# A change to a kernel

A Trainium2 kernel in raw Bass. Each change is traced through the code before it is run; then its result is given, and at the end why.

## The inputs

From the reference program:

~~~python
D_MODEL = 2048
BATCH = 1
SEQ = 256
DEPTH = 2
DEC_BATCH = 8
DEC_SEQ = 8
PAST_LEN = 2048
PAGE_SIZE = 128
N_MIXERS = 2
N_DELTA_LAYERS = (DEPTH + 1) // N_MIXERS
N_POOL_LAYERS = DEPTH // N_MIXERS
EXPAND = 2
D_INNER = EXPAND * D_MODEL
HEAD_DIM = 128
N_QK_HEADS = D_MODEL // HEAD_DIM
N_V_HEADS = D_INNER // HEAD_DIM
QK_DIM = N_QK_HEADS * HEAD_DIM
CONV_WIDTH = 4
CONV_DIM = 2 * QK_DIM + D_INNER
DELTA_IN_DIM = CONV_DIM + D_INNER + 2 * N_V_HEADS
CHUNK = 64
POOL_WINDOWS = (2, 4, 8, 16)
N_POOL_GROUPS = len(POOL_WINDOWS)
POOL_GROUP_DIM = D_INNER // N_POOL_GROUPS
POOL_BUF = max(POOL_WINDOWS) - 1
NORM_EPS = 1e-6
kernel_name = 'hybrid_gated_delta_pool_decoder_step'
_drawn_inputs = setup_inputs
def setup_inputs(seed: int = 0) -> dict:
    key = jax.random.key(seed)
    ks = jax.random.split(key, 20)
    f32 = jnp.float32
    nd, npl = N_DELTA_LAYERS, N_POOL_LAYERS
    dt = jnp.exp(jax.random.uniform(ks[7], (nd, N_V_HEADS), f32, np.log(1e-3), np.log(1e-1)))
    return {
        'x_prompt': jax.random.normal(ks[0], (BATCH, SEQ, D_MODEL), f32),
        'x_sample': jax.random.normal(ks[1], (DEC_BATCH, DEC_SEQ, D_MODEL), f32),
        'state_delta': 0.1 * jax.random.normal(ks[2], (nd, DEC_BATCH, N_V_HEADS, HEAD_DIM, HEAD_DIM), f32),
        'cache_conv': jax.random.normal(ks[3], (nd, DEC_BATCH, CONV_WIDTH - 1, CONV_DIM), f32),
        'cache_pool': jax.random.normal(ks[4], (npl, DEC_BATCH, POOL_BUF, D_INNER), f32),
        'norm_w': 1.0 + 0.02 * jax.random.normal(ks[5], (DEPTH, D_MODEL), f32),
        'final_norm_w': 1.0 + 0.02 * jax.random.normal(ks[6], (D_MODEL,), f32),
        'delta_w_in': jax.random.normal(ks[8], (nd, D_MODEL, DELTA_IN_DIM), f32) * D_MODEL ** -0.5,
        'delta_conv_w': jax.random.normal(ks[9], (nd, CONV_WIDTH, CONV_DIM), f32) * CONV_WIDTH ** -0.5,
        'delta_a_log': jnp.log(jax.random.uniform(ks[10], (nd, N_V_HEADS), f32, 1.0, 16.0)),
        'delta_dt_bias': dt + jnp.log(-jnp.expm1(-dt)),
        'delta_o_norm_w': 1.0 + 0.02 * jax.random.normal(ks[11], (nd, HEAD_DIM), f32),
        'delta_w_out': jax.random.normal(ks[12], (nd, D_INNER, D_MODEL), f32) * D_INNER ** -0.5,
        'pool_w_in': jax.random.normal(ks[13], (npl, D_MODEL, 2 * D_INNER), f32) * D_MODEL ** -0.5,
        'pool_w_group': jax.random.normal(ks[14], (npl, N_POOL_GROUPS, POOL_GROUP_DIM, POOL_GROUP_DIM), f32) * POOL_GROUP_DIM ** -0.5,
        'pool_scale': 1.0 + 0.02 * jax.random.normal(ks[15], (npl, D_INNER), f32),
        'pool_w_out': jax.random.normal(ks[16], (npl, D_INNER, D_MODEL), f32) * D_INNER ** -0.5,
    }
def setup_inputs(seed=0):
    import zlib
    import numpy as np
    out = dict(_drawn_inputs(seed))
    spreads = {}
    factors = {'final_norm_w': 2.789, 'delta_o_norm_w': 4.822, 'pool_scale': 6.801}
    for name, (base, spread) in spreads.items():
        noise = np.random.default_rng([zlib.crc32(name.encode()), seed]).standard_normal(out[name].shape)
        drawn = base * np.exp(spread * noise) if base else spread * noise
        out[name] = __import__('jax').numpy.asarray(drawn.astype(out[name].dtype))
    for name, factor in factors.items():
        out[name] = (out[name] * factor).astype(out[name].dtype)
    return out
~~~

## The kernel

This version passes the check below. Parts that the changes do not touch are left out, as marked.

~~~python
import concourse.bass as bass
from concourse import mybir
P = 128
NPT, NSEQ, SLEN = 256, 8, 8
T = NPT + NSEQ * SLEN
DM, DI = 2048, 4096
KT = DM // P
NH = DM // P
QKV = 2 * DM + DI
TAPS = 4
SW = SLEN + TAPS - 1
S_AT = NPT + TAPS - 1
# ... lines 13 to 21 left out
NEG = -1e30
LEVELS = 7
S_LEVELS = 3
# ... lines 25 to 31 left out
POOL = OUT_A + 64
OUT_B = POOL + 40 * NG
J_POOL = 16
J_OUT_B = J_POOL + 12 * NG
V_SCALE, V_O = 3 * KT, 5 * KT
GC, NBETA, HBETA, NBE, EGC, DEC = (5 * k for k in range(6))
EGL = 30
def build(nc, x_prompt, x_sample, state_delta, cache_conv, cache_pool, norm_w, final_norm_w, delta_w_in,
          delta_conv_w, delta_a_log, delta_dt_bias, delta_o_norm_w, delta_w_out, pool_w_in, pool_w_group,
          pool_scale, pool_w_out, y_prompt, y_sample, new_sd_p, new_cc_p, new_cp_p, new_sd_s, new_cc_s, new_cp_s):
    def place(at, name, shape, dt=F32):
        size = 1 if dt == U8 else 4
        for n in shape:
            size *= n
        t = nc.alloc_sbuf_tensor_at(name, [P] + list(shape), dt, offset=at[0])
        at[0] += (size + 31) // 32 * 32
        return t
# ... lines 49 to 59 left out
    level = place(m, "level", [LEVELS, P], U8)
# ... lines 61 to 64 left out
    table = place(m, "table", [NH, 50])
    small = place(m, "small", [64])
# ... lines 67 to 73 left out
    silu = place(a, "silu", [4, CV])
    convout = place(a, "convout", [4, CV])
    gate = place(a, "gate", [2, T])
# ... lines 77 to 83 stand in the diff
    xm = place(a, "xm", [5, P])
    ym = place(a, "ym", [5, P])
# ... lines 86 to 91 stand in the diff
    ud_s = place(a, "ud_s", [2, P])
    ud = place(a, "ud", [2, P])
    u_m = place(a, "u_m", [3, P])
    kq_in = place(a, "kq_in", [2, NSEQ * SLEN])
    ksqs = place(a, "ksqs", [2, P])
    o_m = amat
# ... lines 98 to 103 stand in the diff
    sq = place(g, "sq", [4, T])
    rb = place(g, "rb", [T])
    vrow = place(g, "vrow", [P])
    crow = place(g, "crow", [2, P])
    lv = place(g, "lv", [LEVELS, P])
# ... lines 109 to 143 left out
    ps = nc.alloc_psum_tensor("ps", [P, 8, 512], F32)
    D0, D1, D2, D3 = (ps[:, n, :] for n in (4, 5, 6, 7))
# ... lines 146 to 148 left out
    def E(name):
        if name not in sems:
            sems[name] = nc.alloc_semaphore(name)
        return sems[name]
# ... lines 153 to 158 left out
        for e in ENG:
            eng.wait_ge(E(f"{e}_round"), n)
    def blocks(v, n):
# ... lines 162 to 167 stand in the diff
    def sample_cols(n0, n1):
# ... lines 169 to 174 stand in the diff
        if not (isinstance(n, int) and n < 4):
            sp.wait_ge(E("w_hi"), n - 3)
            sp.wait_ge(E("w_lo"), n - 3)
        for dst, src in halves:
            sp.dma_start(dst, src).then_inc(E(f"w_landed{slot}"), 16)
    def one_block(slot, w3, k0, c1):
        dst = wraw[:, slot, :].rearrange("p (k c) -> p k c", k=PK)
        return ((dst[:, 0:2, :], w3[:, k0:k0 + 2, bass.ds(c1, 256)]),
                (dst[:, 2:4, :], w3[:, k0 + 2:k0 + 4, bass.ds(c1, 256)]))
# ... lines 184 to 202 left out
    with nc.Block() as block:
        @block.sync
        def _(sp):
# ... lines 206 to 233 left out
            def decays(d):
                sp.dma_start(dec[:].rearrange("p u c -> p (u c)"),
                             gc_dram.rearrange("r c -> (r c)")[bass.ds(d * (5 * P), 5 * P)].partition_broadcast(P)
                             ).then_inc(E("dec_landed"), 16)
# ... lines 238 to 251 left out
            def cache_store(i):
                sp.wait_ge(E("cc_out"), i + 1)
                s_rows, p_rows = new_cc_s[0].rearrange("b r c -> (b r) c"), new_cc_p[0, 0]
                for n0, n1, c0 in ((0, 1, i * P), (1, 2, i * P + DM), (2, 4, i * 256 + 2 * DM)):
                    v = cc_out[:, n0:n1, :].rearrange("p n c -> p (n c)")
                    sp.dma_start(s_rows[:, bass.ds(c0, (n1 - n0) * P)], v[0:24, :]).then_inc(E("cc_dma"), 16)
                    sp.dma_start(p_rows[:, bass.ds(c0, (n1 - n0) * P)], v[24:27, :]).then_inc(E("cc_dma"), 16)
# ... lines 259 to 267 left out
            sp.wait_ge(E("table"), 1)
# ... lines 269 to 274 left out
                head_piece(1, HEADS + 12, j)
            cache_store(0)
# ... lines 277 to 283 stand in the diff
                sp.wait_ge(E("cc_t"), i)
                cache_rows(i)
                for j in range(12):
# ... lines 287 to 290 left out
                    if j == 7:
                        sp.wait_ge(E("delta_out"), i * 48 - 32)
# ... lines 293 to 299 stand in the diff
                load(sp, OUT_A + j, j, one_block(j, w_out, PK * j, 0))
            cache_store(NH - 1)
            states_out(NH - 2)
            sp.wait_ge(E("delta_out"), 48 * (NH - 1) + 16)
            states_in(NH - 1)
            states_out(NH - 1)
        @block.gpsimd
        def _(pool):
            gp = nc.gpsimd
            for t in (ident, mask_p, tri_p, blk_s):
                gp.memset(t[:], 0.0 if t in (ident, mask_p) else 1.0).then_inc(E("consts"), 1)
            gp.memset(ones[:], 1.0).then_inc(E("consts"), 1)
            gp.memset(minushalf[:], -0.5).then_inc(E("consts"), 1)
            gp.memset(lv[:], 1.0).then_inc(E("consts"), 1)
            gp.memset(seqmask[:], 1.0).then_inc(E("consts"), 1)
            pool.wait_ge(E("consts"), 8)
            def keep_where(out, in_, base, pattern, cm, fill, op=ALU.is_ge):
                return gp.affine_select(out=out, in_=in_, compare_op=op, fill=fill, base=base, pattern=pattern,
                                        channel_multiplier=cm)
            NB = P // SLEN
            keep_where(ident[:], ident[:], 0, [[-1, P]], 1, 1.0, ALU.not_equal).then_inc(E("ident"), 1)
            keep_where(tri_p[:], tri_p[:], 0, [[1, P]], -1, 0.0).then_inc(E("consts"), 1)
            keep_where(blk_s[:], blk_s[:], 0, [[-SLEN, NB], [0, SLEN]], 1, 0.0).then_inc(E("consts"), 1)
            keep_where(mask_p[:], mask_p[:], 0, [[-1, P]], 1, NEG).then_inc(E("consts"), 1)
            pool.wait_ge(E("consts"), 11)
            keep_where(mask_s[:], mask_p[:], SLEN - 1, [[SLEN, NB], [0, SLEN]], -1, NEG).then_inc(E("consts"), 1)
            keep_where(tri_s[:], tri_p[:], 0, [[-SLEN, NB], [0, SLEN]], 1, 0.0).then_inc(E("consts"), 1)
            keep_where(blk_s[:], blk_s[:], SLEN - 1, [[SLEN, NB], [0, SLEN]], -1, 0.0).then_inc(E("consts"), 1)
            pool.wait_ge(E("ident"), 1)
            for h in range(2):
                gp.tensor_copy(shift[:, 64 * h:64 * h + 64], ident[:, 64:P]).then_inc(E("consts"), 1)
            pool.wait_ge(E("consts"), 16)
            for step, (base, pattern, cm) in enumerate(((0, [[-SLEN, NSEQ]], 1), (SLEN - 1, [[SLEN, NSEQ]], -1))):
                for h in range(2):
                    v = seqmask[64 * h:64 * h + 64, :]
                    keep_where(v, v, base, pattern, cm, 0.0).then_inc(E("consts"), 1)
# ... lines 336 to 358 stand in the diff
                    last = gp.tensor_tensor(xm[:, u, :], ident[:], ones[:], ALU.mult)
                last.then_inc(E("x_init"), 1)
                pool.wait_ge(E("sum_sb"), n)
                gp.tensor_tensor(small[:, 8:14], small[:, 0:6], minushalf[:, 0:6], ALU.pow).then_inc(E("rnorm"), 1)
                pool.wait_ge(E("rnorm"), n)
                pool.wait_ge(E("cur"), n)
                gp.tensor_tensor(small[:, 16:20].rearrange("p (v c) -> p v c", v=2),
# ... lines 366 to 379 stand in the diff
                pool.wait_ge(E("osum_sb"), n)
                gp.tensor_tensor(small[:, 32:37], small[:, 24:29], minushalf[:, 0:5], ALU.pow).then_inc(E("ro"), 1)
# ... lines 382 to 389 stand in the diff
            for k in range(0, KT, 2):
                act.wait_ge(E("tiles_t"), k + 1)
# ... lines 392 to 408 left out
            sc.activation(gvec[:, 0, :], gvec[:, 0, :], ACT.Exp).then_inc(E("g_act"), 1)
            act.wait_ge(E("graw"), 1)
            sc.activation(gt[:], graw[:, :, 0:32], ACT.Tanh, scale=0.5).then_inc(E("g_act"), 1)
# ... lines 412 to 414 left out
            sc.activation(ge[:], ge[:], ACT.Exp, scale=-1.0).then_inc(E("g_act"), 1)
            act.wait_ge(E("g_act"), 4)
            sc.activation(ge[:], ge[:], ACT.Ln, bias=1.0).then_inc(E("g_act"), 1)
# ... lines 418 to 426 left out
            sc.activation(table[:, :, EGL:EGL + 20], table[:, :, EGL:EGL + 20], ACT.Exp).then_inc(E("t_exp"), 1)
# ... lines 428 to 466 left out
            def cc_store(i):
# ... lines 468 to 470 left out
                sc.activation(cc_out[0:27, :, :], blocks(D3[0:27, :], 4), ACT.Copy).then_inc(E("cc_out"), 1)
            def halves(v, k):
                return v.rearrange("p (j h b) -> p j h b", h=2, b=1 << k)[:, :, 1, :]
            def copy_units(dst, name, samples):
                last = sc.activation(dst[:, 0:4, :], blocks(D0, 4), ACT.Copy)
                if samples:
                    last = sc.activation(dst[:, 4, :], D1[:, 0:P], ACT.Copy)
                last.then_inc(E(name), 1)
# ... lines 479 to 484 stand in the diff
                sc.activation(silu[:, 0:2, :], convout[:, 0:2, :], ACT.Tanh, scale=0.5).then_inc(E("th_qk"), 1)
                act.wait_ge(E("conv"), n * 16)
                sc.activation(silu[:, 2:4, :], convout[:, 2:4, :], ACT.Tanh, scale=0.5).then_inc(E("th_v"), 1)
                split(0)
                act.wait_ge(E("silu"), n)
                for q in range(2):
                    sc.activation(samp[:, q, :].rearrange("p (o b s) -> p o b s", o=2, b=NSEQ),
                                  sample_cols(q, q + 1).to_broadcast([P, 2, NSEQ, SLEN]), ACT.Copy)
# ... lines 493 to 496 left out
                for q, bank in ((1, D1), (0, D0)):
                    for u in range(3):
                        last = sc.activation(sq_tok[:, q, P * u:P * u + P], bank[:, P * u:P * u + P], ACT.Square,
                                             accum_out=small[:, 54 + 3 * q + u:55 + 3 * q + u])
# ... lines 501 to 503 left out
                sc.activation(gate[:], zraw[:], ACT.Tanh, scale=0.5).then_inc(E("z_tanh"), 1)
                split(2)
                act.wait_ge(E("kn_ps"), n)
                sc.activation(k_t[:], blocks(D3[:, 0:384], 3), ACT.Copy)
                sc.activation(kq_in[:, 0, :], D3[:, 256:320], ACT.Copy)
                sc.activation(kq_in[:, 1, :], samp[:, 0, 0:64], ACT.Copy).then_inc(E("k_t"), 1)
# ... lines 510 to 518 stand in the diff
                    if k < S_LEVELS:
                        last = sc.activation(halves(p1[:, 4, :], k), halves(D1[:, 0:P], k), ACT.Copy)
                    last.then_inc(E("p"), 1)
# ... lines 522 to 528 stand in the diff
                        act.wait_ge(E("ksqs_ps"), n)
                        sc.activation(ksqs[:], blocks(D3[:, 0:256], 2), ACT.Copy).then_inc(E("ksqs"), 1)
                act.wait_ge(E("u0_ps"), n)
                sc.activation(u_m[:], blocks(D1[:, 0:384], 3), ACT.Copy).then_inc(E("u0"), 1)
# ... lines 533 to 537 left out
                sc.activation(s_p[:], blocks(D0[:, 0:256], 2), ACT.Copy).then_inc(E("s0"), 1)
                split(9)
                act.wait_ge(E("u1_ps"), n)
                sc.activation(u_m[:, 0:2, :], blocks(D2[:, 0:256], 2), ACT.Copy).then_inc(E("u1"), 1)
                split(10)
                act.wait_ge(E("o_all"), n)
# ... lines 544 to 548 left out
                sc.activation(small[:, 60:61], ones[:, 0:1], ACT.Copy).then_inc(E("act_round"), 1)
# ... lines 550 to 564 left out
            sc.activation(small[:, 61:62], ones[:, 0:1], ACT.Copy).then_inc(E("act_round"), 1)
# ... lines 566 to 579 left out
        def _(dve):
# ... lines 581 to 599 left out
            v.tensor_scalar(rb[:], ps[:, 0, 0:T], 1.0 / DM, EPS, ALU.mult, ALU.add).then_inc(E("ms"), 1)
# ... lines 601 to 628 left out
            v.tensor_copy(graw[:, 2, :], D1[:, 0:64]).then_inc(E("graw"), 1)
            dve.wait_ge(E("graw"), 1)
            dve.wait_ge(E("gvec_in"), 32)
            v.tensor_tensor(gy[:], graw[:, :, 32:64], gvec[:, 1:2, :].to_broadcast([P, 3, 32]), ALU.add).then_inc(E("gy"), 1)
# ... lines 633 to 643 left out
            v.scalar_tensor_tensor(gg[:], gy[:], 0.0, ge[:], ALU.max, ALU.add).then_inc(E("g_vec"), 1)
# ... lines 645 to 655 left out
            v.tensor_scalar(ge[:], gt[:], 0.25, 0.25, ALU.mult, ALU.add).then_inc(E("g_vec"), 1)
# ... lines 657 to 672 left out
            v.tensor_scalar(blocks(gct[:], NH), table[:, :, GC:GC + 5], -1.0, None, ALU.mult).then_inc(E("gct"), 1)
            split_lo(dve, HEADS + 6, 2)
            dve.wait_ge(E("g_pe"), 4)
            v.tensor_copy(gcr[0:80, :], D1[0:80, 0:P]).then_inc(E("gcr"), 1)
            split_lo(dve, HEADS + 7, 3)
            dve.wait_ge(E("t_exp"), 1)
            v.tensor_tensor(table[:, :, NBE:NBE + 5], table[:, :, NBETA:NBETA + 5], table[:, :, EGC:EGC + 5], ALU.mult
# ... lines 680 to 687 stand in the diff
                    dve.wait_ge(E("next"), i + 1)
                    dve.wait_ge(E("cc_evac"), i + 1)
                    dve.wait_ge(E("v_evac" if half else "qk_evac"), i + 1)
                    dve.wait_ge(E("conv_zero"), 1)
                for q in range(2 * half, 2 * half + 2):
                    if j == 0:
                        ins = v.tensor_scalar(convout[:, q, :], convin[:, q, 0:CV], cwcur[:, q, 0:1], None, ALU.mult)
                    else:
                        dve.wait_ge(E("conv"), done + (2 * (j - 1) + q % 2 + 1))
                        ins = v.scalar_tensor_tensor(convout[:, q, :], convin[:, q, j:j + CV], cwcur[:, q, j:j + 1],
                                                     convout[:, q, :], ALU.mult, ALU.add)
# ... lines 699 to 704 stand in the diff
                last.then_inc(E("diff"), 1)
            def delta(n, d, split, conv_next, weights_next, decays_next):
                rounds(dve, n)
                dve.wait_ge(E("table"), 1)
                v.tensor_copy(cur[:], table[:, bass.ds(d, 1), :].rearrange("p h c -> p (h c)")).then_inc(E("cur"), 1)
                weights_next()
                dve.wait_ge(E("th_qk"), n)
                v.scalar_tensor_tensor(silu[:, 0:2, :], silu[:, 0:2, :], 1.0, convout[:, 0:2, :], ALU.add, ALU.mult)
# ... lines 713 to 722 left out
                v.tensor_scalar(small[:, 3:6], small[:, 57:60], 4 * EPS, None, ALU.add).then_inc(E("sum_sb"), 1)
                v.tensor_scalar(vb[:, 4, :], D1[:, 384:512], cur[:, HBETA + 4:HBETA + 5], None, ALU.mult).then_inc(E("vb"), 1)
                dve.wait_ge(E("rnorm"), n)
                v.tensor_tensor(k_tok[:], blocks(D1[:, 0:384], 3), wide(small[:, 11:14], 3), ALU.mult).then_inc(E("k_tok"), 1)
                dve.wait_ge(E("z_tanh"), n)
                v.scalar_tensor_tensor(gate[:], gate[:], 1.0, zraw[:], ALU.add, ALU.mult).then_inc(E("gate"), 1)
                split(2)
                dve.wait_ge(E("kk_ps"), n)
                dve.wait_ge(E("dec"), n)
                for u in range(5):
                    last = v.scalar_tensor_tensor(lmat[:, u, :], D0[:, P * (u % 2 if u < 4 else 2):P * (u % 2 if u < 4 else 2) + P],
# ... lines 734 to 740 stand in the diff
                v.copy_predicated(xm[:], level[:, 0:1, :].to_broadcast([P, 5, P]), lmat[:]).then_inc(E("x"), 1)
# ... lines 742 to 752 stand in the diff
                        decays_next()
                    if k >= 3:
                        conv_next(0, k - 3)
                    if k == 4:
                        dve.wait_ge(E("ksqs_t"), n)
                        dve.wait_ge(E("rqe"), n)
                        v.scalar_tensor_tensor(vb[:, 4, :], D3[:, 256:384], cur[:, NBE + 4:NBE + 5], vb[:, 4, :], ALU.mult, ALU.add
                                               ).then_inc(E("r4"), 1)
                        v.tensor_scalar(o_m[:, 4, :], D3[:, 384:512], small[:, 20:21], None, ALU.mult).then_inc(E("o4"), 1)
# ... lines 762 to 764 left out
                v.tensor_tensor(ud[:], u_m[:, 0:2, :], wide(cur[:, DEC:DEC + 4:2], 2), ALU.mult).then_inc(E("ud0"), 1)
                for q in range(2):
                    r = slice(64 * q, 64 * q + 64)
                    last = v.tensor_scalar(ud_s[r, q, :], u_m[r, 2, :], cur[r, DEC + 4:DEC + 5], None, ALU.mult)
# ... lines 769 to 776 stand in the diff
                    last = v.scalar_tensor_tensor(vb[:, u, :], D1[:, P * q:P * q + P], cur[:, NBE + u:NBE + u + 1], vb[:, u, :],
                                                  ALU.mult, ALU.add)
                last.then_inc(E("r1"), 1)
                for q in range(2):
                    last = v.tensor_scalar(o_m[:, 2 * q + 1, :], D1[:, 256 + P * q:384 + P * q], small[:, 17 + 2 * q:18 + 2 * q],
# ... lines 782 to 784 left out
                dve.wait_ge(E("u1"), n)
                dve.wait_ge(E("s0_ps"), n)
# ... lines 787 to 793 stand in the diff
                                                  D1[:, P * q:P * q + P], ALU.mult, ALU.add)
                last.then_inc(E("sp_final"), 1)
                def states(q):
                    dve.wait_ge(E("ss_ps"), (n - 1) * 4 + (q + 1))
                    w = s_s[:, 2 * q:2 * q + 2, :, :].rearrange("p b v c -> p (b v c)")
                    v.tensor_tensor(w, (D2, D3)[q % 2], w, ALU.add).then_inc(E("ss_sum"), 1)
# ... lines 800 to 803 left out
                v.tensor_scalar(small[:, 24:29], small[:, 48:53], 1.0 / P, EPS, ALU.mult, ALU.add).then_inc(E("osum_sb"), 1)
# ... lines 805 to 809 left out
                v.tensor_tensor(o_m[:], o_m[:], wide(small[:, 32:37], 5), ALU.mult).then_inc(E("on"), 1)
# ... lines 811 to 819 left out
            dve.wait_ge(E("table"), 1)
# ... lines 821 to 825 left out
            v.tensor_copy(small[:, 62:63], ones[:, 0:1]).then_inc(E("dve_round"), 1)
# ... lines 827 to 831 left out
        def _(pe):
            mm = nc.tensor.matmul
            tr = nc.tensor.transpose
            def one(out, lhsT, rhs):
                return mm(out, lhsT, rhs, start=True, stop=True)
# ... lines 837 to 902 left out
            one(D1[:, 0:64], shift[:], gtail[:]).then_inc(E("g_pe"), 1)
# ... lines 904 to 909 left out
            one(D3[:, 0:256], ones[0:64, :], gsb[0:64, :, :].rearrange("p b h -> p (b h)")).then_inc(E("g_pe"), 1)
            project(0, 16, 8)
            pe.wait_ge(E("gct"), 1)
            tr(D1[0:80, 0:P], gct[:], ident[:]).then_inc(E("g_pe"), 1)
# ... lines 914 to 922 left out
            one(D2[:, 0:1], ident[:], ones[:, 0:1]).then_inc(E("pe_round"), 1)
            def delta(n, fill, cached_landed, cached_in, cached_out, cached_gone):
# ... lines 925 to 941 left out
                for u in range(3):
                    last = tr(D3[:, P * u:P * u + P], k_tok[:, u, :], ident[:])
                last.then_inc(E("kn_ps"), 1)
                fill(1)
                pe.wait_ge(E("k_t"), n)
                pe.wait_ge(E("sum_sb"), n)
                for u in range(3):
                    last = one(D0[:, P * u:P * u + P], k_t[:, u, :], k_t[:, u, :])
                last.then_inc(E("kk_ps"), 1)
# ... lines 951 to 957 stand in the diff
                    for u in range(5 if samples else 4):
# ... lines 959 to 976 stand in the diff
                    for u in range(5 if s else 4):
                        o = D0[:, P * u:P * u + P] if u < 4 else D1[:, 0:P]
                        last = one(upper(o, k), lmat[:, u, :], upper(ym[:, u, :], k))
# ... lines 980 to 994 stand in the diff
                            for q in range(2):
                                o = D3[:, 0:256].rearrange("p (m v b s) -> p m v b s", m=2, v=2, b=NSEQ)[:, :, q, b, :]
                                last = one(o, s_s[:, b, q, :], kq_in[:, :, SLEN * b:SLEN * b + SLEN])
                        last.then_inc(E("ksqs_ps"), 1)
                    if k == 3:
                        pe.wait_ge(E("ksqs"), n)
                        for q in range(2):
                            last = tr(D3[:, 256 + P * q:384 + P * q], ksqs[:, q, :], ident[:])
                        last.then_inc(E("ksqs_t"), 1)
                    fill(1)
                pe.wait_ge(E("y"), n * LEVELS)
# ... lines 1006 to 1015 left out
                one(D0[:, 0:256], k_tok[:, 0, :], ud[:].rearrange("p v c -> p (v c)")).then_inc(E("s0_ps"), 1)
# ... lines 1017 to 1020 left out
                one(D1[:, 256:512], silu[:, 0, P:2 * P], sp2).then_inc(E("ksqs1"), 1)
# ... lines 1022 to 1024 left out
                pe.wait_ge(E("o_c0"), n)
# ... lines 1026 to 1035 left out
                one(D1[:, 0:256], k_tok[:, 1, :], ud[:].rearrange("p v c -> p (v c)")).then_inc(E("s1_ps"), 1)
# ... lines 1037 to 1053 left out
                one(D2[:, 0:1], ident[:], ones[:, 0:1]).then_inc(E("pe_round"), 1)
                fill(None)
            def beside(i):
                at = [0]
                def fill(count):
                    count = 48 - at[0] if count is None else count
                    project(i, at[0], count)
                    at[0] += count
                return fill
            with pe.Fori(1, NH) as i:
                fill = beside(i)
# ... lines 1065 to 1081 left out
    def norm_scale(dve, r):
        dve.wait_ge(E("ssum"), 10 * r)
        nc.vector.tensor_scalar(rb2[:], D0[:, 0:T], 1.0 / DM, EPS, ALU.mult, ALU.add).then_inc(E("ms"), 1)
# ... lines 1085 to 1090 left out
    def output_projection(first, w3, job0, r):
        last_phase = r == 2
        split_base = 8 * (r - 1)
        with nc.Block() as block:
            @block.sync
            def _(sp):
# ... lines 1097 to 1103 left out
                if not last_phase:
                    sp.wait_ge(E("cc_dma"), 96 * NH)
                    sp.wait_ge(E("delta_out"), 48 * NH + 16)
                    for pc in range(4):
                        load(sp, first + 64 + pc, pc, one_block(pc, pw_in, PK * pc, 0))
                if last_phase:
# ... lines 1110 to 1116 left out
                    sp.wait_ge(E("cc_dma"), 96 * NH)
                    sp.wait_ge(E("delta_out"), 48 * NH + 16)
                    sp.wait_ge(E("cp_dma"), 32 * NH + 16)
# ... lines 1120 to 1123 left out
            def _(act):
                sc = nc.scalar
                for half in range(2):
# ... lines 1127 to 1135 left out
                    def square(i, jb):
                        act.wait_ge(E(f"free{jb}"), i + (job0 + 8) // 2 + 2)
                        act.wait_ge(E("ssum"), i * 2 + (10 * (r - 1) + jb + 1))
                        sc.activation(sqp[:, jb, :, :], ht[:, bass.ds(i * 4 + 2 * jb, 2), :], ACT.Square).then_inc(E("sqp"), 1)
# ... lines 1140 to 1158 left out
            def _(dve):
                v = nc.vector
                if r == 1:
                    for pair in range(2):
                        v.tensor_copy(small[:, pair:pair + 1], ones[:, 0:1]).then_inc(E(f"free{pair}"), 1)
                for half in range(2):
# ... lines 1165 to 1170 left out
                    def job(i, jb, count, half=half):
# ... lines 1172 to 1178 left out
                        v.tensor_tensor(tiles, ps[:, 2 * jb:2 * jb + 2, 0:T], tiles, ALU.add).then_inc(E(f"free{jb}"), 1)
# ... lines 1180 to 1192 left out
            def _(pe):
                mm = nc.tensor.matmul
                def add_squares(jb, i, stop=False):
                    pe.wait_ge(E("sqp"), i * 2 + (9 * (r - 1) + 1 + jb))
                    mm(D0[:, 0:T], ones[:], sqp[:, 1 - jb, 0, :], start=False, stop=False)
                    mm(D0[:, 0:T], ones[:], sqp[:, 1 - jb, 1, :], start=False, stop=stop).then_inc(E("ssum"), 1)
                pe.wait_ge(E("sqp"), 9 * (r - 1) + 1)
                mm(D0[:, 0:T], ones[:], sqp[:, 1, 0, :], start=True, stop=False).then_inc(E("ssum"), 1)
# ... lines 1201 to 1224 left out
    with nc.Block() as block:
# ... lines 1226 to 1228 left out
        def _(sp):
            sp.dma_start(new_cp_s[0, :, 0:PB - SLEN, :], cache_pool[0, :, SLEN:PB, :]).then_inc(E("cp_dma"), 16)
            cp = cache_pool[0].rearrange("b r c -> (b r) c")
            for gi in range(NG):
                base = POOL + 40 * gi
                wg = pool_w_group[0, gi].rearrange("(k p) c -> p k c", p=P)
                def cached_and_z(t):
                    sp.wait_ge(E("cp_t"), t + (4 * gi + 1))
                    sp.dma_start(cp_in[0:NSEQ * PB, :], cp[:, bass.ds(t * 256 + 1024 * gi, 256)]).then_inc(E("cp_landed"), 16)
# ... lines 1238 to 1250 left out
        def _(pool):
            gp = nc.gpsimd
            gp.memset(ubuf[:, :, 0:PB], 0.0).then_inc(E("pool_zero"), 1)
# ... lines 1254 to 1256 left out
            gp.memset(rcount[:, :, PB:PB + 1], 1.0).then_inc(E("rcount"), 1)
        @block.scalar
        def _(act):
            sc = nc.scalar
            norm_act(act, 1, KT)
            for c, name in enumerate(("ptail", "cp_out")):
                sc.activation(small[:, 8 + c:9 + c], ones[:, 0:1], ACT.Copy).then_inc(E(name), 1)
            for gi in range(NG):
                base, g4 = POOL + 40 * gi, 4 * gi
                def split(t, q):
                    split_hi(act, t * 8 + (base + LEAD + q), (LEAD + q) % 4)
                with act.Fori(0, 4) as t:
# ... lines 1269 to 1275 left out
                    act.wait_ge(E("w_used"), t * 8 + (base + 4))
                    sc.activation(ubuf[:, :, PB:PS_AT], ps[:, 0:2, 0:NPT], ACT.Copy)
                    sc.activation(pool_strips(ubuf, PB, SLEN), toks(ps[:, 0:2, NPT:T]), ACT.Copy).then_inc(E("free0"), 1)
# ... lines 1279 to 1285 left out
                    act.wait_ge(E("w_used"), base)
                    sc.activation(phi[:, bass.ds(t * 2, 2), :], pooled[:], ACT.Copy).then_inc(E("p_hi"), 1)
                    act.wait_ge(E("cp_o"), t + (g4 + 2))
                    act.wait_ge(E("cp_dma"), t * 32 + (32 * g4 + 16))
                    sc.activation(cp_out[0:79, :], D2[0:79, 0:256], ACT.Copy).then_inc(E("cp_out"), 1)
                    act.wait_ge(E("cp_out"), t + (g4 + 2))
                    c = bass.ds(t * 256 + 1024 * gi, 256)
                    act.dma_start(new_cp_s[0, :, PB - SLEN:PB, c], cp_out[0:64, :]).then_inc(E("cp_dma"), 16)
# ... lines 1294 to 1296 left out
                    act.wait_ge(E("w_used"), t * 8 + (base + 8))
# ... lines 1298 to 1302 left out
        def _(dve):
# ... lines 1304 to 1316 left out
            for gi, win in enumerate(WINDOWS):
                base, g4 = POOL + 40 * gi, 4 * gi
# ... lines 1319 to 1323 left out
                with dve.Fori(0, 4) as t:
# ... lines 1325 to 1328 left out
                    src, at = ubuf, t * adds + sums_before(gi)
# ... lines 1330 to 1375 left out
        def _(pe):
            for c, name in enumerate(("cp_t", "cp_o")):
                nc.tensor.matmul(D3[:, c:c + 1], ident[:], ones[:, 0:1], start=True, stop=True).then_inc(E(name), 1)
            for gi in range(NG):
                base, g4, job = POOL + 40 * gi, 4 * gi, J_POOL // 2 + 6 * gi
# ... lines 1381 to 1438 left out
~~~

## The check

Each version is built for the chip and then run in the instruction-level simulator with its race detector on. The run must end, and the outputs must be finite and agree with the reference within bounds. A version can fail by a data race, a semaphore race, a deadlock, NaN or inf, wrong values, a read of memory that it has not written, or a refusal by the build. The simulator fills memory that was never written with NaN and refuses most reads of bytes that still belong to an earlier tile.

## Change 1, to the kernel above

~~~diff
--- before.py
+++ after.py
@@ -77,7 +77,6 @@
     samp = place(a, "samp", [3, P])
     k_tok = place(a, "k_tok", [3, P])
     k_t = place(a, "k_t", [3, P])
-    qk_r = place(a, "qk_r", [3, P])
     vb = place(a, "vb", [5, P])
     dec = place(a, "dec", [5, P])
     lmat = place(a, "lmat", [5, P])
@@ -86,6 +85,9 @@
     p1 = place(a, "p1", [5, P])
     amat = place(a, "amat", [5, P])
     a_t = place(a, "a_t", [5, P])
+    dec_t = place(a, "dec_t", [5, P])
+    hide_p = place(a, "hide_p", [P])
+    hide_s = place(a, "hide_s", [P])
     k_m = place(a, "k_m", [NSEQ, P])
     s_s = place(a, "s_s", [NSEQ, 2, P])
     s_p = place(a, "s_p", [2, P])
@@ -98,6 +100,7 @@
     cur = place(a, "cur", [50])
     cwcur = place(a, "cwcur", [4, TAPS])
     gc_next = place(a, "gc_next", [5])
+    ngc_next = place(a, "ngc_next", [5])
     g = [shared]
     ht = place(g, "ht", [KT, T])
     xtok = place(g, "xtok", [3, DM])
@@ -162,6 +165,8 @@
         return v.rearrange("p (u c) -> p u c", u=n)
     def wide(v, n):
         return v.rearrange("p (u o) -> p u o", o=1).to_broadcast([P, n, P])
+    def wide_row(v, n):
+        return v[:].rearrange("p (o c) -> p o c", o=1).to_broadcast([P, n, P])
     def conv_strips(t, n0, n1, skip, take):
         v = t[:, n0:n1, S_AT:].rearrange("p n (b s) -> p n b s", s=SW)
         return v[:, :, :, skip:skip + take]
@@ -169,6 +174,8 @@
         return silu[:, n0:n1, NPT:CV].rearrange("p n (b s) -> p n b s", s=SW)[:, :, :, TAPS - 1:]
     def toks(v):
         return v.rearrange("p n (b s) -> p n b s", s=SLEN)
+    def upper(v, k):
+        return v.rearrange("p (j h b) -> p j h b", h=2, b=1 << k)[:, :, 1, :]
     def pool_strips(t, skip, take):
         return t[:, :, PS_AT:].rearrange("p n (b s) -> p n b s", s=PSW)[:, :, :, skip:skip + take]
     def load(sp, n, slot, halves):
@@ -277,7 +284,7 @@
             for j in range(4, 12):
                 if j == 10:
                     sp.wait_ge(E("l_mat"), 1)
-                    sp.wait_ge(E("a_mat"), 1)
+                    sp.wait_ge(E("hidden"), 1)
                     decays(1)
                 head_piece(1, HEADS + 12, j)
             with sp.Fori(2, NH) as i:
@@ -293,7 +300,7 @@
                         states_in(i - 1)
                     if j == 10:
                         sp.wait_ge(E("l_mat"), i)
-                        sp.wait_ge(E("a_mat"), i)
+                        sp.wait_ge(E("hidden"), i)
                         decays(i)
                     head_piece(i, i * 12 + HEADS, j)
             for j in range(4):
@@ -336,23 +343,42 @@
                     pool.wait_ge(E("consts"), 16 + 2 * step + h + 1)
             for step in range(3):
                 for k in range(LEVELS):
-                    b = 1 << k
+                    b = 1 << (k if k < LEVELS - 1 else S_LEVELS - 1)
                     v = lv[:, k, :].rearrange("p (j r) -> p j r", r=2 * b)
                     n = P // (2 * b)
-                    base, pattern, cm = ((-b, [[-2 * b, n], [0, 2 * b]], 1), (2 * b - 1, [[2 * b, n], [0, 2 * b]], -1),
-                                         (b - 1, [[0, n], [-1, 2 * b]], 0))[step]
+                    if k < LEVELS - 1:
+                        base, pattern, cm = ((-b, [[-2 * b, n], [0, 2 * b]], 1), (2 * b - 1, [[2 * b, n], [0, 2 * b]], -1),
+                                             (b - 1, [[0, n], [-1, 2 * b]], 0))[step]
+                    else:
+                        base, pattern, cm = ((0, [[-2 * b, n], [0, 2 * b]], 1), (b - 1, [[2 * b, n], [0, 2 * b]], -1),
+                                             (-b, [[0, n], [1, 2 * b]], 0))[step]
                     keep_where(v, v, base, pattern, cm, 0.0).then_inc(E("consts"), 1)
                 pool.wait_ge(E("consts"), 20 + LEVELS * (step + 1))
             gp.tensor_copy(level[:], lv[:]).then_inc(E("c_all"), 1)
             pool.wait_ge(E("x_lo"), KT)
             pool.wait_ge(E("ht_saved"), 16)
             gp.memset(convin[:, :, 0:TAPS - 1], 0.0).then_inc(E("conv_zero"), 1)
+            def decay_hidden(i):
+                pool.wait_ge(E("hide"), 3)
+                pool.wait_ge(E("dec_landed"), i * 16 + 16)
+                if not isinstance(i, int) or i:
+                    pool.wait_ge(E("at"), i)
+                gp.tensor_tensor(dec_t[:, 0:4, :], dec[:, 0:4, :], wide_row(hide_p, 4), ALU.add)
+                gp.tensor_tensor(dec_t[:, 4, :], dec[:, 4, :], hide_s[:], ALU.add).then_inc(E("hidden"), 1)
+            pool.wait_ge(E("table"), 1)
+            pool.wait_ge(E("c_all"), 1)
+            gp.memset(hide_p[:], 0.0).then_inc(E("hide"), 1)
+            pool.wait_ge(E("hide"), 1)
+            keep_where(hide_p[:], hide_p[:], 0, [[1, P]], -1, -NEG).then_inc(E("hide"), 1)
+            pool.wait_ge(E("hide"), 2)
+            keep_where(hide_s[:], hide_p[:], 0, [[-SLEN, NB], [0, SLEN]], 1, -NEG).then_inc(E("hide"), 1)
+            decay_hidden(0)
             for e in ("pe", "act", "dve"):
                 pool.wait_ge(E(f"{e}_round"), 1)
             gp.memset(ud_s[:], 0.0)
             gp.memset(p1[:], 0.0)
             gp.memset(small[:], 0.0).then_inc(E("pool_round"), 1)
-            def delta(n):
+            def delta(n, next_hidden):
                 rounds(pool, n)
                 pool.wait_ge(E("ident"), 1)
                 for u in range(5):
@@ -366,14 +392,10 @@
                                  small[:, 8:10].rearrange("p (o c) -> p o c", o=1).to_broadcast([P, 2, 2]),
                                  cur[:, EGC:EGC + 4].rearrange("p (v c) -> p v c", v=2), ALU.mult)
                 gp.tensor_tensor(small[:, 20:21], small[:, 10:11], cur[:, EGC + 4:EGC + 5], ALU.mult).then_inc(E("rqe"), 1)
-                pool.wait_ge(E("dec"), n)
-                pool.wait_ge(E("qk_r"), n)
-                for v in range(2):
-                    gp.tensor_tensor(amat[:, 2 * v:2 * v + 2, :], qk_r[:, 0:2, :], dec[:, 2 * v:2 * v + 2, :], ALU.mult)
-                gp.tensor_tensor(amat[:, 4, :], qk_r[:, 2, :], dec[:, 4, :], ALU.mult).then_inc(E("a_mat"), 1)
                 pool.wait_ge(E("k_tok"), n)
                 gp.tensor_tensor(k_m[:], k_tok[:, 2:3, :].to_broadcast([P, NSEQ, P]), wide(seqmask[:], NSEQ), ALU.mult
                                  ).then_inc(E("k_m"), 1)
+                next_hidden()
                 pool.wait_ge(E("ksqs_ps"), n)
                 sv = s_s[:].rearrange("p b v c -> p (b v) c")
                 gp.tensor_tensor(sv, sv, wide(cur[:, EGL + 4:EGL + 20], 16), ALU.mult).then_inc(E("s_scaled"), 1)
@@ -382,8 +404,8 @@
                 pool.wait_ge(E("ro"), n)
                 gp.tensor_tensor(small[:, 40:41], ones[:, 0:1], ones[:, 0:1], ALU.mult).then_inc(E("pool_round"), 1)
             with pool.Fori(1, NH) as i:
-                delta(i)
-            delta(NH)
+                delta(i, lambda i=i: decay_hidden(i))
+            delta(NH, lambda: None)
         @block.scalar
         def _(act):
             sc = nc.scalar
@@ -479,6 +501,10 @@
             def decays(n):
                 act.wait_ge(E("diff"), n)
                 sc.activation(dec[:], dec[:], ACT.Exp).then_inc(E("dec"), 1)
+                act.wait_ge(E("hidden"), n)
+                for u in range(5):
+                    last = sc.activation(dec_t[:, u, :], dec_t[:, u, :], ACT.Exp, scale=-1.0, bias=ngc_next[:, u:u + 1])
+                last.then_inc(E("dec_t"), 1)
             def delta(n, split, cached, next_decays):
                 rounds(act, n)
                 act.wait_ge(E("conv"), n * 16 - 8)
@@ -510,9 +536,6 @@
                 split(3)
                 act.wait_ge(E("xt"), (n - 1) * LEVELS + 1)
                 copy_units(ym, "y", True)
-                act.wait_ge(E("at_ps"), n)
-                sc.activation(a_t[:, 0:4, :], blocks(D2, 4), ACT.Copy)
-                sc.activation(a_t[:, 4, :], D3[:, 0:P], ACT.Copy).then_inc(E("a_t"), 1)
                 for k in range(1, LEVELS):
                     act.wait_ge(E("lp"), (n - 1) * (LEVELS - 1) + k)
                     last = sc.activation(halves(p1[:, 0:4, :].rearrange("p u c -> p (u c)"), k), halves(D0, k), ACT.Copy)
@@ -522,7 +545,10 @@
                     if k < 6:
                         split(3 + k)
                     act.wait_ge(E("xt"), (n - 1) * LEVELS + (k + 1))
-                    copy_units(ym, "y", k < S_LEVELS)
+                    if k < LEVELS - 1:
+                        copy_units(ym, "y", k < S_LEVELS - 1)
+                    else:
+                        sc.activation(ym[0:64, 0:4, 64:P], blocks(D2, 4)[0:64, :, 64:P], ACT.Copy).then_inc(E("y"), 1)
                     if k == 4:
                         next_decays()
                     if k == 2:
@@ -680,8 +706,9 @@
                             ).then_inc(E("table"), 1)
             def conv_weights(i):
                 v.tensor_copy(cwcur[:], convw[:, bass.ds(i, 1), :, :].rearrange("p h q t -> p (h q) t"))
-                v.tensor_copy(gc_next[:], table[:, bass.ds(i, 1), GC:GC + 5].rearrange("p h c -> p (h c)")
-                              ).then_inc(E("next"), 1)
+                v.tensor_copy(gc_next[:], table[:, bass.ds(i, 1), GC:GC + 5].rearrange("p h c -> p (h c)"))
+                v.tensor_scalar(ngc_next[:], table[:, bass.ds(i, 1), GC:GC + 5].rearrange("p h c -> p (h c)"), -1.0, None, ALU.mult
+                                ).then_inc(E("next"), 1)
             def conv(i, half, j):
                 done = i * 16 + 8 * half
                 if j == 0:
@@ -699,6 +726,7 @@
                     ins.then_inc(E("conv"), 1)
             def decay_exponents(i):
                 dve.wait_ge(E("dec_landed"), i * 16 + 16)
+                dve.wait_ge(E("hidden"), i + 1)
                 for u in range(5):
                     last = v.scalar_tensor_tensor(dec[:, u, :], dec[:, u, :], gc_next[:, u:u + 1],
                                                   mask_p[:] if u < 4 else mask_s[:], ALU.add, ALU.add)
@@ -734,7 +762,10 @@
                                                   cur[:, NBETA + u:NBETA + u + 1], dec[:, u, :], ALU.mult, ALU.mult)
                 last.then_inc(E("l_mat"), 1)
                 dve.wait_ge(E("qk_ps"), n)
-                v.tensor_tensor(qk_r[:], blocks(D1[:, 0:384], 3), wide(small[:, 8:11], 3), ALU.mult).then_inc(E("qk_r"), 1)
+                dve.wait_ge(E("dec_t"), n)
+                for q in range(2):
+                    v.tensor_tensor(a_t[:, 2 * q:2 * q + 2, :], blocks(D1[:, 0:256], 2), dec_t[:, 2 * q:2 * q + 2, :], ALU.mult)
+                v.tensor_tensor(a_t[:, 4, :], D1[:, 256:384], dec_t[:, 4, :], ALU.mult).then_inc(E("at"), 1)
                 dve.wait_ge(E("c_all"), 1)
                 dve.wait_ge(E("x_init"), n)
                 dve.wait_ge(E("l_mat"), n)
@@ -742,11 +773,14 @@
                 split(3)
                 for k in range(1, LEVELS):
                     dve.wait_ge(E("c_all"), 1)
-                    dve.wait_ge(E(f"lx{k}"), n)
-                    last = v.copy_predicated(xm[:, 0:4, :], level[:, k:k + 1, :].to_broadcast([P, 4, P]), blocks(D2, 4))
-                    if k < S_LEVELS:
-                        last = v.copy_predicated(xm[:, 4, :], level[:, k, :], D3[:, 0:P])
-                    last.then_inc(E("x"), 1)
+                    if k < LEVELS - 1:
+                        dve.wait_ge(E(f"lx{k}"), n)
+                        last = v.copy_predicated(xm[:, 0:4, :], level[:, k:k + 1, :].to_broadcast([P, 4, P]), blocks(D2, 4))
+                        if k < S_LEVELS - 1:
+                            last = v.copy_predicated(xm[:, 4, :], level[:, k, :], D3[:, 0:P])
+                        if k == S_LEVELS - 1:
+                            last = v.copy_predicated(upper(ym[:, 4, :], k), upper(level[:, LEVELS - 1, :], k), upper(D3[:, 0:P], k))
+                        last.then_inc(E("x"), 1)
                     if k < 6:
                         split(3 + k)
                     if k == 3:
@@ -769,8 +803,9 @@
                 last.then_inc(E("ud_s"), 1)
                 dve.wait_ge(E("au0_ps"), n)
                 dve.wait_ge(E("o4"), n)
-                v.tensor_copy(o_m[:, 0:4:2, :], blocks(D2[:, 0:256], 2))
-                v.tensor_tensor(o_m[:, 4, :], D2[:, 256:384], o_m[:, 4, :], ALU.add).then_inc(E("o_c0"), 1)
+                v.tensor_scalar(o_m[:, 0:4:2, :], blocks(D2[:, 0:256], 2), small[:, 8:9], None, ALU.mult)
+                v.scalar_tensor_tensor(o_m[:, 4, :], D2[:, 256:384], small[:, 10:11], o_m[:, 4, :], ALU.mult, ALU.add
+                                       ).then_inc(E("o_c0"), 1)
                 dve.wait_ge(E("ksqs1"), n)
                 for q in range(2):
                     u = 2 * q + 1
@@ -787,7 +822,8 @@
                 v.tensor_tensor(ud[:], u_m[:, 0:2, :], wide(cur[:, DEC + 1:DEC + 5:2], 2), ALU.mult).then_inc(E("ud1"), 1)
                 dve.wait_ge(E("au1_ps"), n)
                 dve.wait_ge(E("o1"), n)
-                v.tensor_tensor(o_m[:, 1:4:2, :], blocks(D0[:, 0:256], 2), o_m[:, 1:4:2, :], ALU.add).then_inc(E("o_all"), 1)
+                v.scalar_tensor_tensor(o_m[:, 1:4:2, :], blocks(D0[:, 0:256], 2), small[:, 9:10], o_m[:, 1:4:2, :], ALU.mult, ALU.add
+                                       ).then_inc(E("o_all"), 1)
                 dve.wait_ge(E("s1_ps"), n)
                 for q in range(2):
                     last = v.scalar_tensor_tensor(s_p[:, q, :], s_p[:, q, :], cur[:, EGL + 2 + q:EGL + 3 + q],
@@ -951,7 +987,7 @@
                 pe.wait_ge(E("vb"), n)
                 for u in range(3):
                     q = silu[:, 0, P * u:P * u + P] if u < 2 else samp[:, 0, :]
-                    last = one(D1[:, P * u:P * u + P], q, k_t[:, u, :])
+                    last = one(D1[:, P * u:P * u + P], k_t[:, u, :], q)
                 last.then_inc(E("qk_ps"), 1)
                 fill(3)
                 def units(dst0, dst1, lhs, rhs, name, samples):
@@ -959,18 +995,15 @@
                         o = dst0[:, P * u:P * u + P] if u < 4 else dst1[:, 0:P]
                         last = one(o, lhs[:, u, :], rhs[:, u, :])
                     last.then_inc(E(name), 1)
-                def upper(v, k):
-                    return v.rearrange("p (j h b) -> p j h b", h=2, b=1 << k)[:, :, 1, :]
                 def turned(dst0, dst1, src, name, samples):
                     for u in range(5 if samples else 4):
                         o = dst0[:, P * u:P * u + P] if u < 4 else dst1[:, 0:P]
                         last = tr(o, src[:, u, :], ident[:])
                     last.then_inc(E(name), 1)
-                pe.wait_ge(E("x"), (n - 1) * LEVELS + 1)
+                pe.wait_ge(E("x"), (n - 1) * (LEVELS - 1) + 1)
                 turned(D0, D1, xm, "xt", True)
                 fill(1)
-                pe.wait_ge(E("a_mat"), n)
-                turned(D2, D3, amat, "at_ps", True)
+                pe.wait_ge(E("at"), n)
                 for k in range(1, LEVELS):
                     s = k < S_LEVELS
                     pe.wait_ge(E("y"), (n - 1) * LEVELS + k)
@@ -980,15 +1013,21 @@
                     last.then_inc(E("lp"), 1)
                     fill(1)
                     pe.wait_ge(E("p"), (n - 1) * (LEVELS - 1) + k)
-                    if k == 1:
-                        pe.wait_ge(E("a_t"), n)
-                    units(D2, D3, p1, xm, f"lx{k}", s)
+                    if k == LEVELS - 1:
+                        for u in range(4):
+                            last = one(D2[:, P * u + 64:P * u + P], xm[:, u, :], p1[:, u, 64:P])
+                        last.then_inc(E("xt"), 1)
+                        fill(1)
+                        break
+                    if k == S_LEVELS - 1:
+                        one(upper(D3[:, 0:P], k), xm[:, 4, :], upper(p1[:, 4, :], k))
+                    units(D2, D3, p1, xm, f"lx{k}", k < S_LEVELS - 1)
                     fill(2 if k == 1 else 1)
-                    pe.wait_ge(E("x"), (n - 1) * LEVELS + (k + 1))
-                    turned(D0, D1, xm, "xt", s)
+                    pe.wait_ge(E("x"), (n - 1) * (LEVELS - 1) + (k + 1))
+                    turned(D0, D1, xm, "xt", k < S_LEVELS - 1)
                     if k == 2:
                         pe.wait_ge(E("state_landed"), n * 32)
-                        pe.wait_ge(E("x"), (n - 1) * LEVELS + 3)
+                        pe.wait_ge(E("x"), (n - 1) * (LEVELS - 1) + 3)
                         for b in range(NSEQ):
                             if b in (3, 6):
                                 fill(1)
~~~

### Trace

1. The hunks, in order.
- Buffers: `qk_r` goes. `dec_t` [5,P], `hide_p`, `hide_s` and `ngc_next` arrive.
- Helpers: `wide_row` is new, and `upper` moves to outer scope.
- SP: `decays(1)` and `decays(i)` wait on `hidden` instead of `a_mat`.
- Pool: the last `lv` level gets another mask. `decay_hidden` is added, the `amat` products go, and `next_hidden()` follows `k_m`.
- ACT: `decays` also makes `dec_t`. The `a_t` copies go. The k=6 evacuation writes a quarter of `ym`.
- DVE: `ngc_next`, a `hidden` wait, `a_t` from D1, six `x` increments per head, a sample write to `ym`, and query norms on the outputs.
- PE: QK is transposed, the A transposes go, and k=2 (sample) and k=6 write the transposed product directly.

2. Masks. `hide_p` keeps 0 where c-p>=0 and is 1e30 elsewhere. `hide_s` also requires p>=8*(c//8). `gct` is minus GC, so `dec` arrives as -gc_c. ACT computes exp(-(-gc_c+hide) - gc_p) = exp(gc_c-gc_p) for c>=p, and exp(-1e30)=0 elsewhere. That is the transpose of `dec`, whose mask keeps p>=c. No inf-inf arises, because 1e30 is finite.

3. Orientation of A. `one(D1..., k_t[:, u, :], q)` gives k^T q, indexed [key, query]. `a_t[2q+c] = D1 block c * dec_t[2q+c]` matches `lmat`, which uses block `u % 2`. Is the query norm lost? It is now a per-partition factor on outputs: `small[:, 8:9]` for units 0 and 2, `small[:, 9:10]` for 1 and 3, `small[:, 10:11]` for 4. The `o4` and `o1` terms use small[20] and small[17], small[19], which already contain the norm, and these are added unscaled. The values agree. Each such DVE instruction has one tensor input in PSUM, within the limit the Trainium skill's PSUM page sets.

4. `dec` hazards. Raw `dec` must be read by Pool before DVE overwrites it: `dve.wait_ge(E("hidden"), i + 1)` closes that. The DMA for head i must follow all readers of head i-1: `l_mat` >= i covers DVE, and through `dec` ACT; `hidden` >= i covers Pool. For i=1 both are 1, for i=2 both are 2, for i=15 both are 15. The first `decay_hidden` tensor_tensor carries no increment; each Q7 core takes instructions in order and the second completes only when all eight cores signal, so `hidden` covers both.

5. `dec_t` hazards. Pool rewrites it after `at` >= i, which DVE raises after reading `dec_t` of delta(i). ACT exponentiates after `hidden` >= n, and DVE reads after `dec_t` >= n. `ngc_next` is written on DVE before `next`; ACT waits on `diff`, raised by a later DVE instruction. It is rewritten by `weights_next()` only after `rounds(dve, n)`, while ACT reads it in the previous delta, before its `act_round`. No open reader remains.

6. Could `next_hidden()` close a cycle? In delta(1) Pool waits for `dec_landed` 32, from `decays(1)`, needing `l_mat` 1 and `hidden` 1. Both precede. In a middle delta(8) the DMA is at SP's j==10, after piece 9. DVE already needed that landing at k==3 through `dec_landed`. What Pool now holds back is `s_scaled`, wanted by the late state updates. The solve through k=5, with its ACT and DVE splits, needs `ksqs_ps`, made from unscaled `s_s`, and not `s_scaled`. Pool reaches the call after `k_tok`, which is early. The last `delta(NH)` passes an empty lambda. No cycle on the printed lines.

7. Counts. `x`: one at level 0 plus k=1..5 is 6, and all visible waits use (LEVELS-1); at n=2 the first is 7 and the last 12. `xt`: 1 + 5 + the k=6 increment = 7. `y`: first copy, k=1..5 and the k=6 copy = 7, matching `n * LEVELS`. `lp` and `p` stay at 6. `lx6` has neither producer nor waiter now.

8. k=6 algebra. Formerly p1^T xm gave rows of X L X, masked into xm and transposed. Now `one(D2[:, P*u+64:P*u+P], xm, p1[:, u, 64:P])` gives xm^T p1, the transpose, columns 64 to 127. ACT stores rows 0 to 63 there, exactly the transposed level-6 block. The rest of `ym` is the k=5 transpose. PE waited for `x` 6 before reusing D2, so DVE's k=5 read is over.

9. Sample unit. At k=1 `k < S_LEVELS - 1` still updates xm[4] and copies D1 to ym[4]. At k=2 the product goes to `upper(D3, 2)`. DVE copies it into ym[4] under level 6, built with b=4: p in [8j, 8j+3], r>=4, the transpose of level 2. ACT's k=2 copy touches only units 0 to 3. PE's read of ym[4] at `lp` precedes `lx2`, which DVE waits on. PE waits for `x` +3 before `ksqs_ps` overwrites D3. Order closed.

10. Dropped waits. PE no longer waits for `a_t` at k=1, but no transposes sit in D2 or D3 any more. D3's earlier contents were evacuated before `k_t`, which PE waits on. D1 with QK is read before `x` level 0 on the same DVE queue, and PE's `turned(D0, D1, ...)` waits for that. `break` at k=6 skips one `fill(1)`; `fill(None)` takes up the remainder to 48. Could later splits need that piece used earlier? The remaining fills and the split waits are left out, so this stays a small risk.

11. First writes and aliasing. `hide_p`, `hide_s` and `dec_t` are written by Pool before any `*_round`. If `a` starts where `g` does, they lie at about 38784 to 42368, inside `xtok` (20480 to 45056), dead long before `table`, which Pool waits on. Under that assumption `s_s` moves to 46464 to 54656 and now meets `lv` at 52992, whose last read raises `c_all`. The base of `a` and the first `states_in` with its waits are left out, so whether that load follows `c_all` is not shown. Growth is about 2 KiB against an unseen limit.

12. Weighing. The arithmetic, counts and visible orders all close. Residual risks are the shifted arena and the skipped fill, neither shown to fail. The riskiest new access is Pool's read of raw `dec` against DVE's in-place update, closed by `dve.wait_ge(E("hidden"), i + 1)`. A pass is forecast.

Verdict before the run: it passes the check (chance of passing: 75 in 100).

### Result

The version passed the check. It also gave the right result on a Trainium2 chip.

## Why change 1 passed

A near version failed with a data race:

~~~text
RaceCondition: Single-core race (core 0)
WRITE(hide_p_86) without proper synchronization with prior op READ(lv_106) which is Pool instruction #48, but this WRITE is only synchronized with Pool instructions through #47.
Prior Instruction I-633 :  PL TensorCopy wait:S[consts]>=41 out=[dt.uint8@level_59_set:[[896, 128], [1, 896]]] in=[dt.float32@lv_106_set:[[896, 128], [1, 896]]]  update:S[c_all]++1
Current Instruction I-638 :  PL Memset wait:S[table]>=1 out=[dt.float32@hide_p_86_set:[[128, 128], [1, 128]]] mode=Const constant=0  update:S[hide]++1
~~~

From that version to this one:

~~~diff
--- before.py
+++ after.py
@@ -344,9 +344,13 @@
             for step in range(3):
                 for k in range(LEVELS):
-                    b = 1 << k
+                    b = 1 << (k if k < LEVELS - 1 else S_LEVELS - 1)
                     v = lv[:, k, :].rearrange("p (j r) -> p j r", r=2 * b)
                     n = P // (2 * b)
-                    base, pattern, cm = ((-b, [[-2 * b, n], [0, 2 * b]], 1), (2 * b - 1, [[2 * b, n], [0, 2 * b]], -1),
-                                         (b - 1, [[0, n], [-1, 2 * b]], 0))[step]
+                    if k < LEVELS - 1:
+                        base, pattern, cm = ((-b, [[-2 * b, n], [0, 2 * b]], 1), (2 * b - 1, [[2 * b, n], [0, 2 * b]], -1),
+                                             (b - 1, [[0, n], [-1, 2 * b]], 0))[step]
+                    else:
+                        base, pattern, cm = ((0, [[-2 * b, n], [0, 2 * b]], 1), (b - 1, [[2 * b, n], [0, 2 * b]], -1),
+                                             (-b, [[0, n], [1, 2 * b]], 0))[step]
                     keep_where(v, v, base, pattern, cm, 0.0).then_inc(E("consts"), 1)
                 pool.wait_ge(E("consts"), 20 + LEVELS * (step + 1))
@@ -363,4 +367,5 @@
                 gp.tensor_tensor(dec_t[:, 4, :], dec[:, 4, :], hide_s[:], ALU.add).then_inc(E("hidden"), 1)
             pool.wait_ge(E("table"), 1)
+            pool.wait_ge(E("c_all"), 1)
             gp.memset(hide_p[:], 0.0).then_inc(E("hide"), 1)
             pool.wait_ge(E("hide"), 1)
@@ -775,7 +780,5 @@
                             last = v.copy_predicated(xm[:, 4, :], level[:, k, :], D3[:, 0:P])
                         if k == S_LEVELS - 1:
-                            up = upper(ym[:, 4, :], k)
-                            dve.wait_ge(E("y"), (n - 1) * LEVELS + k)
-                            last = v.tensor_tensor(up, upper(D3[:, 0:P], k), up, ALU.add)
+                            last = v.copy_predicated(upper(ym[:, 4, :], k), upper(level[:, LEVELS - 1, :], k), upper(D3[:, 0:P], k))
                         last.then_inc(E("x"), 1)
                     if k < 6:
~~~

The easiest place to break was the first write of `hide_p`. The arena named `a` overlaps the set-up buffers in `g`, and the near version's message shows `hide_p_86` lying on `lv_106`. Pool's last reader of `lv` is `gp.tensor_copy(level[:], lv[:]).then_inc(E("c_all"), 1)`, instruction I-633. The near version's memset, I-638, waited only on `S[table]>=1`. The checker credited it with Pool instructions "through #47", while the copy is #48.

The passing version adds `pool.wait_ge(E("c_all"), 1)` before `gp.memset(hide_p[:], 0.0)`, so the copy has completed first. The deciding rule comes from the message: program order on Pool is not credited as ordering a write behind an earlier read, so a semaphore wait or an explicit drain is needed.

The other two differences, the last `lv` mask and `copy_predicated` in place of the add into `ym`, do not bear on this race; the values the add would have given are not run.

Both instructions cover all partitions from the same start, so each Q7 core would meet its own share in order. Harm from the near version on a chip is therefore unlikely, and not run.

The trace in hindsight. The forecast was right, but the main risk was misplaced. Step 11 is false in "inside `xtok` (20480 to 45056)": the message puts `hide_p` on `lv`, 52992 to 56576 from the start of `g`. The addresses it counted from the printed lines therefore fail, those for `hide_s`, `dec_t` and `s_s` included; whether `a` starts elsewhere than `g`, or left-out lines place buffers in `a` ahead of `silu`, is not shown. Its cover, "`table`, which Pool waits on", is not what protects `hide_p`; the near version had that wait and raced. Step 11 did name `c_all` as raised by the last read of `lv`, but only for `s_s`.

Step 12 is false in naming Pool's read of raw `dec` "The riskiest new access"; it is the `hide_p` memset. The run settles the doubts over space, the `s_s` load and the skipped `fill(1)`. Steps 10 and 11 rested on left-out lines.

To carry over. When a change places new buffers in an arena that overlaps set-up scratch and writes them early, find the last reader of each buffer that may lie beneath, and have the write ordered behind that reader's completion, by a semaphore wait or an explicit drain or barrier, even where reader and writer are both Pool instructions.
